# A change to a kernel

A Trainium2 kernel in Tile for eight cores. Each change is traced through the code before it is run; then its result is given, and at the end why.

## The inputs

From the reference program:

~~~python
D_MODEL = 2048
BATCH = 1
SEQ = 256
DEPTH = 1
HEAD_DIM = 128
N_MIX_HEADS = D_MODEL // HEAD_DIM
N_HEADS_A = 4
N_HEADS_B = 6
N_HEADS_C = 6
DILATED_PATTERNS = ((128, 1), (512, 4), (2048, 16))
C_HEADS_PER_PATTERN = N_HEADS_C // len(DILATED_PATTERNS)
OUT_WIDTH = (N_HEADS_A + N_HEADS_B + C_HEADS_PER_PATTERN) * HEAD_DIM
MOBA_BLOCK = 256
MOBA_TOPK = 3
MOBA_Q_CHUNK = 64
SB_Q_BLOCK = 128
ROPE_THETA = 10000.0
MEM_LEN = 256
CROSS_HEADS = 4
CROSS_HEAD_DIM = 128
D_FF = 4 * D_MODEL
RMS_EPS = 1e-6
NEG_INF = -1e30
kernel_name = "hybrid_moba_stickbreak_dilated_block"
_drawn_inputs = setup_float32
def setup_float32(seed: int = 0) -> dict:
    key = jax.random.key(0)
    ks = jax.random.split(key, 17)
    f32 = jnp.float32
    def nrm(k, shape, scale):
        return jax.random.normal(k, shape, f32) * scale
    def gain(k, shape):
        return 1.0 + 0.02 * jax.random.normal(k, shape, f32)
    cw = CROSS_HEADS * CROSS_HEAD_DIM
    return {
        "x": nrm(ks[0], (BATCH, SEQ, D_MODEL), 1.0),
        "mem": nrm(ks[1], (BATCH, MEM_LEN, D_MODEL), 1.0),
        "g_mix": gain(ks[2], (DEPTH, D_MODEL)),
        "w_in": nrm(ks[3], (DEPTH, D_MODEL, 3 * N_MIX_HEADS * HEAD_DIM), D_MODEL ** -0.5),
        "g_out_a": gain(ks[4], (DEPTH, N_HEADS_A * HEAD_DIM)),
        "g_out_b": gain(ks[5], (DEPTH, N_HEADS_B * HEAD_DIM)),
        "g_out_c": gain(ks[6], (DEPTH, C_HEADS_PER_PATTERN * HEAD_DIM)),
        "w_out": nrm(ks[7], (DEPTH, OUT_WIDTH, D_MODEL), OUT_WIDTH ** -0.5),
        "g_cross": gain(ks[8], (DEPTH, D_MODEL)),
        "g_mem": gain(ks[9], (D_MODEL,)),
        "w_cq": nrm(ks[10], (DEPTH, D_MODEL, cw), D_MODEL ** -0.5),
        "w_ckv": nrm(ks[11], (DEPTH, D_MODEL, 2 * cw), D_MODEL ** -0.5),
        "w_co": nrm(ks[12], (DEPTH, cw, D_MODEL), cw ** -0.5),
        "g_mlp": gain(ks[13], (DEPTH, D_MODEL)),
        "w_up": nrm(ks[14], (DEPTH, D_MODEL, D_FF), D_MODEL ** -0.5),
        "w_down": nrm(ks[15], (DEPTH, D_FF, D_MODEL), D_FF ** -0.5),
        "g_final": gain(ks[16], (D_MODEL,)),
    }
def setup_float32(seed=0):
    import zlib
    import numpy as np
    out = dict(_drawn_inputs(seed))
    spreads = {}
    factors = {'g_out_a': 6.711,
     'g_out_b': 5.355,
     'g_out_c': 8.0,
     'g_cross': 8.0,
     'g_mem': 8.0,
     'g_mlp': 10.331,
     'g_final': 8.506}
    for name, (base, spread) in spreads.items():
        noise = np.random.default_rng([zlib.crc32(name.encode()), seed]).standard_normal(out[name].shape)
        drawn = base * np.exp(spread * noise) if base else spread * noise
        out[name] = __import__('jax').numpy.asarray(drawn.astype(out[name].dtype))
    for name, factor in factors.items():
        out[name] = (out[name] * factor).astype(out[name].dtype)
    return out
def setup_inputs():
    return {k: jnp.asarray(v).astype(jnp.bfloat16) for k, v in setup_float32(0).items()}
~~~

## The kernel

This version passes the check below.

~~~python
import numpy as np
import ml_dtypes
from concourse import mybir
import concourse.bass as bass
BF = mybir.dt.bfloat16
F32 = mybir.dt.float32
HF = mybir.dt.float16
U16 = mybir.dt.uint16
AF = mybir.ActivationFunctionType
ALU = mybir.AluOpType
AX = mybir.AxisListType
G8 = [list(range(8))]
ALLC = ("core_a", "core_b", "hbm")
NEG = -1.0e30
EPS = 1e-6
def input_shard_spec():
    return {
        "w_out": (None, None, ALLC),
        "w_cq": (None, ALLC, None),
        "w_ckv": (None, None, ("core_a", "core_b")),
        "mem": (None, "hbm", None),
        "w_co": (None, None, ALLC),
        "w_up": (None, None, ALLC),
        "w_down": (None, ALLC, None),
        "g_cross": (None, ALLC),
        "g_mlp": (None, ALLC),
        "g_final": (ALLC,),
    }
def _tables():
    inv = 1.0 / (10000.0 ** (np.arange(0, 128, 2, dtype=np.float64) / 128))
    ang = np.arange(256, dtype=np.float64)[None, :] * inv[:, None]
    cos = np.concatenate([np.cos(ang)] * 2, 0).astype(np.float32)
    sin = np.concatenate([np.sin(ang)] * 2, 0).astype(np.float32)
    trig = np.zeros((8, 128, 512), np.float32)
    flags = np.zeros((8, 128, 4), np.float32)
    tab = np.zeros((8, 128, 1024), np.float32)
    q = np.arange(256)[:, None]
    k = np.arange(256)[None, :]
    d = q - k
    for c in range(8):
        isA, isB, isC = c < 2, 2 <= c < 5, c >= 5
        if isB:
            trig[c, :, 0:256] = 1.0
            ok = d > 0
        else:
            trig[c, :, 0:256] = cos
            trig[c, :, 256:512] = sin
            ok = d >= 0
            if c == 5:
                ok = ok & (d <= 128)
            if c == 6:
                ok = ok & (d % 4 == 0)
            if c == 7:
                ok = ok & (d % 16 == 0)
        m = np.where(ok, 0.0, NEG).astype(np.float32)
        mt = m.T
        tab[c, :, 0:128] = mt[0:128, 0:128]
        tab[c, :, 128:256] = m[0:128, 0:128]
        if isB:
            kk = np.arange(128)
            tab[c, :, 256:384] = -(kk[:, None] >= kk[None, :]).astype(np.float32)
            tab[c, :, 384:512] = -1.0
        tab[c, :, 512:640] = mt[0:128, 128:256]
        tab[c, :, 640:768] = mt[128:256, 128:256]
        tab[c, :, 768:1024] = m[128:256, :]
        flags[c, :, 0] = float(not isB)
        flags[c, :, 1] = float(isA)
        flags[c, :, 2] = 1.0 - float(isA)
        flags[c, :, 3] = float(isC)
    sel = np.zeros((8, 128, 23), np.float32)
    for c in range(8):
        sel[c, :, 21] = float(c < 4)
        sel[c, :, 22] = float(c >= 4)
        sel[c, :, 20] = (1.0 / 512 if c < 2 else 1.0 / 768) ** 0.5
    for c in range(5):
        for h in range(2):
            sel[c, :, 10 * h + 2 * c + h] = 1.0
    ident = np.eye(128, dtype=np.float32)
    rot = np.zeros((128, 128), np.float32)
    for i in range(64):
        rot[i + 64, i] = -1.0
        rot[i, i + 64] = 1.0
    cst = np.concatenate([ident, rot], 1)
    return trig, np.concatenate([flags, sel], 2), tab, cst
def kernel(tc, ins, outs):
    nc = tc.nc
    V, S, P, T, Q = nc.vector, nc.scalar, nc.gpsimd, nc.tensor, nc.sync
    trig_np, flags_np, tab_np, cst_np = _tables()
    trig_d = nc.inline_tensor(trig_np.astype(np.float16), name="trig_d")
    flags_d = nc.inline_tensor(flags_np, name="flags_d")
    tab_d = nc.inline_tensor(tab_np.astype(ml_dtypes.bfloat16), name="tab_d")
    cst_d = nc.inline_tensor(cst_np.astype(ml_dtypes.bfloat16), name="cst_d")
    ENG = mybir.EngineType
    with tc.sbuf_pool(name="sb", bufs=1) as sb, tc.psum_pool(name="ps", bufs=1) as pp, \
            tc.manual_schedule(engines={ENG.PE, ENG.Activation, ENG.DVE, ENG.Pool, ENG.SP}):
        def st(name, shape, dt=BF, tag=None):
            return sb.tile(shape, dt, name=name, tag=tag or name)
        def acc(name, shape=(128, 512), dt=F32):
            return pp.tile(list(shape), dt, name=name, tag="acc", bufs=6)
        def tps(name, shape, dt=F32):
            return pp.tile(list(shape), dt, name=name, tag="tp", bufs=2)
        def after(load, trigger):
            tc.add_manual_dep(load.ins, trigger.ins.name,
                              mybir.DependencyInfo(mybir.DependencyClass.Sync, mybir.DependencyReason.DATA),
                              reason="load behind an exchange")
        gr = st("gr", [16, 128])
        S.dma_start(out=gr[:], in_=ins["g_mix"][0].rearrange("(c p) -> c p", p=128))
        cst = st("cst", [128, 256])
        S.dma_start(out=cst[:], in_=cst_d[:, :])
        S.preload_act_table_set("natural_log_exp_and_others")
        ident, rot = cst[:, 0:128], cst[:, 128:256]
        xs = st("xs", [128, 2, 2048])
        def load_x(t):
            return [Q.dma_start(out=xs[:, t, k * 1024:(k + 1) * 1024],
                                in_=ins["x"][0, t * 128:(t + 1) * 128, k * 1024:(k + 1) * 1024]) for k in range(2)]
        load_x(0)
        pid = Q.partition_id()
        w_in = ins["w_in"][0].rearrange("(c p) e -> p c e", p=128)
        wq, wk, wv = st("wq", [128, 16, 256]), st("wk", [128, 16, 256]), st("wv", [128, 16, 256])
        def load_win(w, off):
            for i in range(4):
                Q.dma_start(out=w[:, 4 * i:4 * i + 4], in_=w_in[:, 4 * i:4 * i + 4, bass.ds(pid * 256 + off, 256)])
        load_win(wk, 2048)
        trig = st("trig", [128, 512], HF)
        Q.dma_start(out=trig[:], in_=trig_d.rearrange("c p f -> (c p) f")[bass.ds(pid * 128, 128), :])
        load_win(wq, 0)
        flags = st("flags", [128, 27], F32)
        Q.dma_start(out=flags[:], in_=flags_d.rearrange("c p f -> (c p) f")[bass.ds(pid * 128, 128), :])
        tab = st("tab", [128, 1024])
        def load_tab(k):
            return Q.dma_start(out=tab[:, k * 512:(k + 1) * 512],
                               in_=tab_d.rearrange("c p f -> (c p) f")[bass.ds(pid * 128, 128), k * 512:(k + 1) * 512])
        load_tab(0)
        load_x(1)
        load_win(wv, 4096)
        ms = st("ms", [128, 1, 2048])
        wo = st("wo", [128, 12, 256])
        w_out = ins["w_out"][0].rearrange("(c p) e -> p c e", p=128)
        w_ckv = ins["w_ckv"][0].rearrange("(c p) e -> p c e", p=128)
        wkv = st("wkv", [128, 16, 256])
        xc = st("xc", [128, 2, 256])
        gr2 = st("gr2", [32, 128])
        P.dma_start(out=gr2[0:4], in_=ins["g_out_a"][0].rearrange("(c p) -> c p", p=128))
        P.dma_start(out=gr2[4:10], in_=ins["g_out_b"][0].rearrange("(c p) -> c p", p=128))
        P.dma_start(out=gr2[10:12], in_=ins["g_out_c"][0].rearrange("(c p) -> c p", p=128))
        P.dma_start(out=gr2[12:14], in_=ins["g_cross"][0].rearrange("(c p) -> c p", p=128))
        P.dma_start(out=gr2[14:16], in_=ins["g_mlp"][0].rearrange("(c p) -> c p", p=128))
        P.dma_start(out=gr2[16:32], in_=ins["g_mem"].rearrange("(c p) -> c p", p=128))
        zero = st("zero", [128, 512])
        V.memset(zero[:], 0.0)
        wrm = tps("wrm", [128, 512])
        def warm(n):
            for _ in range(n):
                T.matmul(wrm[:], zero[:, 0:128], zero[:], start=True, stop=True)
        warm(8)
        cc1 = st("cc1", [128, 4], F32)
        V.memset(cc1[:, 0:1], EPS)
        V.memset(cc1[:, 1:2], 1.0)
        V.memset(cc1[:, 2:3], float(-0.5 * np.log(128.0)))
        epsc, onec, lsc = cc1[:, 0:1], cc1[:, 1:2], cc1[:, 2:3]
        ones = st("ones", [128, 128])
        V.memset(ones[:], 1.0)
        identh = st("identh", [128, 128], HF)
        def rstd(out, ss, n, bias=None):
            S.activation(out, ss, AF.Ln, bias=epsc, scale=1.0 / n)
            if bias is None:
                S.activation(out, out, AF.Exp, scale=-0.5)
            else:
                S.activation(out, out, AF.Exp, scale=-0.5, bias=bias)
        PCS = [(0, 0, 128), (0, 128, 128), (1, 0, 128), (1, 128, 96), (1, 224, 32)]
        XS = [4, 0, 0, 0, 0]
        E6 = [(0, 0, 256), (1, 0, 128), (1, 128, 96), (1, 224, 32)]
        ev0 = [st(f"ev0{t}", [128, 8, 2], F32) for t in range(2)]
        ev1 = [st(f"ev1{t}", [128, 8, 264], HF) for t in range(2)]
        ev2 = [st(f"ev2{t}", [128, 8, 66], HF) for t in range(2)]
        ev3 = [st(f"ev3{t}", [128, 8, 64], HF) for t in range(2)]
        ev4 = [st(f"ev4{t}", [128, 8, 256]) for t in range(2)]
        ev5 = [st(f"ev5{i}", [128, 8, n + XS[i]]) for i, (t, c0, n) in enumerate(PCS)]
        ev6 = [st(f"ev6{i}", [128, 8, n + (2 if c0 + n == 256 else 0)]) for i, (t, c0, n) in enumerate(E6)]
        ev7 = st("ev7", [128, 8, 128], HF)
        evs = (ev7, *ev0, *ev1, *ev2, *ev3, *ev4, *ev5, *ev6)
        with tc.collective(replica_groups=G8, shared_outs=[e[:] for e in evs], sems=len(evs)) as cc:
            sems = dict(zip([id(e) for e in evs], cc.sems))
            AG = "R p f -> S p R f"
            A2A = "R p S f -> S p R f"
            def xchg(dst, src, **kw):
                sem = sems[id(dst)]
                inc = cc.remote_dma_broadcast_einops(dst[:].bitcast(U16), src[:].bitcast(U16), remote_sem=sem, **kw)
                trig_ = cc.last_trigger
                cc.wait_inc(sem, inc, acquire=[dst[:]])
                return trig_
            gt = st("gt", [128, 48], F32)
            gmix, gmem, gout, gcr, gml = gt[:, 0:16], gt[:, 16:32], gt[:, 32:44], gt[:, 44:46], gt[:, 46:48]
            fS, fA, nfA, fC, fN, fH0, fH1 = (flags[:, i:i + 1] for i in (0, 1, 2, 3, 24, 25, 26))
            junk = st("junk", [128, 512])
            junkv = st("junkv", [128, 512])
            def turn_pe(src, t, dg, g):
                tp = acc("tpx", (128, 4, 128))
                for c in range(4):
                    c2 = g * 4 + c
                    T.matmul(tp[:, c], src[:, t, c2 * 128:(c2 + 1) * 128], dg[:], start=(c == 0), stop=True, skip_group_check=True)
                return tp
            def turn_out(tp, dst, gains, t, g, on_act):
                if gains is None:
                    o = dst[:, g * 4:g * 4 + 4, t * 128:(t + 1) * 128]
                    S.activation(o, tp[:], AF.Copy) if on_act else V.tensor_copy(o, tp[:])
                elif on_act:
                    for c in range(4):
                        S.activation(dst[:, g * 4 + c, t * 128:(t + 1) * 128], tp[:, c], AF.Copy, scale=gains[:, g * 4 + c:g * 4 + c + 1])
                else:
                    V.tensor_tensor(dst[:, g * 4:g * 4 + 4, t * 128:(t + 1) * 128], tp[:],
                                    gains[:, g * 4:g * 4 + 4].unsqueeze(2).to_broadcast([128, 4, 128]), ALU.mult)
            def sq_part(src, t, k, ssq):
                o = k * 1024
                S.activation(junk[:, 0:512], src[:, t, o:o + 512], AF.Square, accum_out=ssq[:, 4 * t + 2 * k:4 * t + 2 * k + 1])
                V.scalar_tensor_tensor(junkv[:, 0:512], src[:, t, o + 512:o + 1024], 1.0, src[:, t, o + 512:o + 1024], ALU.mult, ALU.mult,
                                       accum_out=ssq[:, 4 * t + 2 * k + 1:4 * t + 2 * k + 2])
            ssx = st("ssx", [128, 8], F32)
            rx = st("rx", [128, 2], F32)
            hT = st("hT", [128, 16, 256], HF)
            dgx = [st(f"dgx{t}", [128, 128], HF) for t in range(2)]
            def xscale(t):
                V.tensor_reduce(rx[:, t:t + 1], ssx[:, 4 * t:4 * t + 4], AX.X, ALU.add)
                rstd(rx[:, t:t + 1], rx[:, t:t + 1], 2048.0)
                V.tensor_scalar(dgx[t][:], ident, rx[:, t:t + 1], None, ALU.mult)
            gp = tps("gp", [128, 16], BF)
            T.transpose(gp[:], gr[:], ident[0:16, 0:16])
            sq_part(xs, 0, 0, ssx)
            sq_part(xs, 0, 1, ssx)
            V.tensor_copy(gt[:, 0:16], gp[:])
            warm(5)
            xscale(0)
            tp0 = [turn_pe(xs, 0, dgx[0], g) for g in range(4)]
            for g in range(4):
                turn_out(tp0[g], hT, gmix, 0, g, g == 1)
            V.tensor_copy(identh[:], ident)
            gp1 = tps("gp1", [128, 32], BF)
            T.transpose(gp1[:], gr2[:], ident[0:32, 0:32])
            V.tensor_copy(gt[:, 32:48], gp1[:, 0:16])
            V.tensor_copy(gt[:, 16:32], gp1[:, 16:32])
            kps = {}
            def projk(t, cs):
                if 0 in cs:
                    kps[t] = acc(f"kps{t}", (128, 2, 128))
                for c in cs:
                    for h in range(2):
                        T.matmul(kps[t][:, h], wk[:, c, h * 128:(h + 1) * 128], hT[:, c, t * 128:(t + 1) * 128],
                                 start=(c == 0 and h == 0), stop=(c == 15), skip_group_check=True)
            projk(0, range(16))
            ssm = st("ssm", [128, 4], F32)
            rm = st("rm", [128, 1], F32)
            dgme = st("dgme", [128, 128], HF)
            def rope_mul(pt, nm, a, n, tt=None):
                if tt is None:
                    tt = []
                b = 256 * len(tt)
                tt.append(st(f"t{len(tt)}{nm}", [128, 2, n], HF))
                V.tensor_tensor(tt[-1][:], pt[:], trig[:, b + a:b + a + n].unsqueeze(1).to_broadcast([128, 2, n]), ALU.mult)
                return tt if len(tt) == 2 else rope_mul(pt, nm, a, n, tt)
            def rope_sum(tt, nm, n, scale):
                rp = tps(f"rp{nm}", [128, 2, n])
                T.matmul(rp[:], ident, tt[0][:], start=True, stop=False)
                T.matmul(rp[:], rot, tt[1][:], start=False, stop=True)
                r = st(f"{nm}r", [128, 2, n], HF)
                S.activation(r[:], rp[:], AF.Copy, scale=scale)
                return r
            memT = st("memT", [128, 16, 128], HF, tag="xs")
            qps = {}
            def projq(t, cs):
                if 0 in cs:
                    qps[t] = acc(f"qps{t}", (128, 2, 128))
                for c in cs:
                    for h in range(2):
                        T.matmul(qps[t][:, h], wq[:, c, h * 128:(h + 1) * 128], hT[:, c, t * 128:(t + 1) * 128],
                                 start=(c == 0 and h == 0), stop=(c == 15), skip_group_check=True)
            vps = {}
            vv = st("vv", [128, 2, 2, 128], HF)
            def projv(t, cs):
                if 0 in cs:
                    vps[t] = acc(f"vps{t}", (128, 2, 128))
                for c in cs:
                    T.matmul(vps[t][:], hT[:, c, t * 128:(t + 1) * 128], wv[:, c], start=(c == 0), stop=(c == 15))
            gsel, gown = st("gsel", [128, 2, 10], F32), st("gown", [128, 2], F32)
            def gains():
                V.tensor_tensor(gsel[:], flags[:, 4:24].rearrange("p (h j) -> p h j", h=2),
                                gout[:, 0:10].unsqueeze(1).to_broadcast([128, 2, 10]), ALU.mult)
                V.tensor_reduce(gown[:], gsel[:], AX.X, ALU.add)
                V.tensor_scalar(gown[:], gown[:], fC, None, ALU.add)
            kt = rope_mul(kps[0], "k0", 0, 128)
            projq(0, range(0, 8))
            kr = [rope_sum(kt, "k0", 128, 1.0), None]
            projq(0, range(8, 16))
            qt0 = rope_mul(qps[0], "q0", 0, 128)
            warm(2)
            qr = [rope_sum(qt0, "q0", 128, float(128 ** -0.5)), None]
            sq_part(xs, 1, 0, ssx)
            NB = [128, 256]
            maskT, maskQ = [tab[:, 0:128], tab[:, 512:768]], [tab[:, 128:256], tab[:, 768:1024]]
            negU, negO = tab[:, 256:384], tab[:, 384:512]
            mnb = [st(f"mnb{t}", [128, 2]) for t in range(2)]
            m4 = [st(f"m4{t}", [128, 2], F32) for t in range(2)]
            zc = [st(f"zc{t}", [128, 2, NB[t]], F32) for t in range(2)]
            sp = [st(f"sp{t}", [128, 2, NB[t]], HF) for t in range(2)]
            pT = [st(f"pT{t}", [128, 2, NB[t]], HF) for t in range(2)]
            dgm = [st(f"dgm{t}", [128, 2, 128]) for t in range(2)]
            cfac = [st(f"cfac{t}", [128, 2], F32) for t in range(2)]
            mmin = [st(f"mmin{t}", [128, 2], F32) for t in range(2)]
            sc = [st(f"sc{t}", [128, 2], F32) for t in range(2)]
            pe1 = [st(f"pe1{t}", [128, 264], HF) for t in range(2)]
            os_ = [st(f"os{t}", [128, 2, 128], HF) for t in range(2)]
            sT, sq, lp = [None, None], [None, None], [None, None]
            PS = {}
            def att_sT(t):
                n = NB[t]
                sT[t] = acc(f"sT{t}", (128, 2, n))
                T.matmul(sT[t][:], ident, maskT[t].unsqueeze(1).to_broadcast([128, 2, n]), start=True, stop=False, skip_group_check=True)
                for h in range(2):
                    for b in range(t + 1):
                        T.matmul(sT[t][:, h, b * 128:(b + 1) * 128], kr[b][:, h], qr[t][:, h], start=False,
                                 stop=(h == 1 and b == t), skip_group_check=True)
                V.tensor_scalar(zc[t][:], sT[t][:], 40.0, None, ALU.min)
            def att_se(t):
                S.activation(zc[t][:], zc[t][:], AF.Exp)
            def att_sl(t):
                S.activation(zc[t][:], zc[t][:], AF.Ln, bias=onec)
            def att_sq(t):
                n = NB[t]
                sq[t] = acc(f"sq{t}", (128, 2, n))
                T.matmul(sq[t][:], ident, maskQ[t].unsqueeze(1).to_broadcast([128, 2, n]), start=True, stop=False, skip_group_check=True)
                for h in range(2):
                    for b in range(t + 1):
                        T.matmul(sq[t][:, h, b * 128:(b + 1) * 128], qr[t][:, h], kr[b][:, h], start=False, stop=(h == 1 and b == t), skip_group_check=True)
                pay = V.tensor_reduce(mnb[t][:], sq[t][:], AX.X, ALU.max, negate=True)
                V.tensor_scalar(m4[t][:], mnb[t][:], fS, None, ALU.mult)
                xchg(ev0[t], m4[t], repeat=AG)
                V.tensor_tensor(dgm[t][:], ident.unsqueeze(1).to_broadcast([128, 2, 128]), m4[t][:].unsqueeze(2).to_broadcast([128, 2, 128]), ALU.mult)
                return pay
            def att_sp(t):
                V.scalar_tensor_tensor(sp[t][:], sT[t][:], 60000.0, zc[t][:], ALU.min, ALU.max)
            def att_p(t):
                for b in range(t + 1):
                    T.matmul(sT[t][:, :, b * 128:(b + 1) * 128], ones[:], dgm[t][:], start=False, stop=False, skip_group_check=True)
                T.matmul(sT[t][:], negU, sp[t][:], start=False, stop=(t == 0), skip_group_check=True)
                if t:
                    T.matmul(sT[t][:, :, 0:128], negO, sp[t][:, :, 128:256], start=False, stop=True, skip_group_check=True)
                S.activation(pT[t][:], sT[t][:], AF.Exp)
            def att_v(t):
                S.activation(vv[:, t], vps[t][:], AF.Copy)
            def att_o1(t):
                V.tensor_reduce(mmin[t][:], ev0[t][:, 5:8].rearrange("p r h -> p h r"), AX.X, ALU.min)
                V.tensor_tensor(mmin[t][:], mmin[t][:], m4[t][:], ALU.subtract)
                S.activation(cfac[t][:], mmin[t][:], AF.Exp, scale=fC)
            def att_o2(t):
                lp[t] = tps(f"lp{t}", [128, 2])
                for h in range(2):
                    for b in range(t + 1):
                        T.matmul(lp[t][:, h:h + 1], pT[t][:, h, b * 128:(b + 1) * 128], ones[:, 0:1], start=(h == 0 and b == 0), stop=(b == t), skip_group_check=True)
                o = PS["o", t] = acc(f"o{t}", (128, 2, 128))
                for h in range(2):
                    for b in range(t + 1):
                        T.matmul(o[:, h], pT[t][:, h, b * 128:(b + 1) * 128], vv[:, b, h], start=(h == 0 and b == 0), stop=(b == t), skip_group_check=True)
                pes = pe1[t][:, 256:264].bitcast(F32)
                V.tensor_scalar(sc[t][:], lp[t][:], fA, nfA, ALU.mult, ALU.add)
                V.reciprocal(sc[t][:], sc[t][:])
                V.tensor_tensor(sc[t][:], sc[t][:], cfac[t][:], ALU.mult)
                V.tensor_tensor(pes[:, 2:4], lp[t][:], cfac[t][:], ALU.mult)
            def att_o3(t):
                V.tensor_tensor(os_[t][:], PS["o", t][:], sc[t][:].unsqueeze(2).to_broadcast([128, 2, 128]), ALU.mult)
            def att_send(t):
                pes = pe1[t][:, 256:264].bitcast(F32)
                tp = tps("tpo", [128, 2, 128], HF)
                for h in range(2):
                    T.transpose(tp[:, h], os_[t][:, h], identh[:])
                for h in range(2):
                    S.activation(junk[:, 0:128], os_[t][:, h], AF.Square, scale=fN, accum_out=pes[:, h:h + 1])
                pay = V.tensor_tensor(pe1[t][:, 0:256].rearrange("p (h q) -> p h q", h=2), tp[:],
                                      gown[:].unsqueeze(2).to_broadcast([128, 2, 128]), ALU.mult)
                xchg(ev1[t], pe1[t], repeat=AG)
                return pay
            att_sT(0)
            att_se(0)
            att_sl(0)
            t00 = att_sq(0)
            for i in range(3):
                after(Q.dma_start(out=wo[:, 4 * i:4 * i + 4], in_=w_out[:, 4 * i:4 * i + 4]), t00)
            for k in range(2):
                after(Q.dma_start(out=ms[:, 0, k * 1024:(k + 1) * 1024], in_=ins["mem"][0][:, k * 1024:(k + 1) * 1024]), t00)
            projv(0, range(0, 12))
            att_sp(0)
            sq_part(xs, 1, 1, ssx)
            att_p(0)
            projv(0, range(12, 16))
            gains()
            att_v(0)
            att_o1(0)
            att_o2(0)
            V.tensor_reduce(rx[:, 1:2], ssx[:, 4:8], AX.X, ALU.add)
            rstd(rx[:, 1:2], rx[:, 1:2], 2048.0)
            att_o3(0)
            V.tensor_scalar(dgx[1][:], ident, rx[:, 1:2], None, ALU.mult)
            t10 = att_send(0)
            tp1 = [turn_pe(xs, 1, dgx[1], g) for g in range(4)]
            wcq = st("wcq", [128, 2, 512])
            wco = st("wco", [128, 4, 256])
            wup = st("wup", [128, 16, 1024])
            w_up = ins["w_up"][0].rearrange("(c p) e -> p c e", p=128)
            def load_up(a, b, trigger):
                for c in range(a, b):
                    after(Q.dma_start(out=wup[:, c], in_=w_up[:, c]), trigger)
            def load_cq(trigger):
                after(Q.dma_start(out=wcq[:], in_=ins["w_cq"][0].rearrange("(c p) e -> p c e", p=128)), trigger)
            def load_co(trigger):
                after(Q.dma_start(out=wco[:], in_=ins["w_co"][0].rearrange("(c p) e -> p c e", p=128)), trigger)
            kc, vc, vT = st("kc", [128, 256], HF), st("vc", [128, 256], HF), st("vT", [128, 256], HF)
            pe7 = st("pe7", [128, 8, 128], HF)
            kvt = st("kvt", [128, 256], HF)
            def kvproj(cs):
                if 0 in cs:
                    PS["kv"] = [acc(f"kvp{h}", (128, 128)) for h in range(2)]
                for c in cs:
                    for h in range(2):
                        T.matmul(PS["kv"][h][:], wkv[:, c, h * 128:(h + 1) * 128], memT[:, c], start=(c == 0), stop=(c == 15))
            def kvsend():
                pv = pe7[:].rearrange("p (a l b) t -> p a l b t", a=2, l=2)
                pay = None
                for h in range(2):
                    o, i_ = pv[:, :, h], PS["kv"][h][:].unsqueeze(1).unsqueeze(1).to_broadcast([128, 2, 2, 128])
                    pay = S.activation(o, i_, AF.Copy) if h else V.tensor_copy(o, i_)
                xchg(ev7, pe7, rearrange=A2A)
                return pay
            def kvpick():
                V.tensor_scalar(kvt[:], ev7[:, 0:2].rearrange("p r t -> p (r t)"), fH0, None, ALU.mult)
                V.scalar_tensor_tensor(kc[:], ev7[:, 2:4].rearrange("p r t -> p (r t)"), fH1, kvt[:], ALU.mult, ALU.add)
                P.tensor_scalar(vt2[:, 0], ev7[:, 4:6].rearrange("p r t -> p (r t)"), fH0, None, ALU.mult)
                P.tensor_scalar(vt2[:, 1], ev7[:, 6:8].rearrange("p r t -> p (r t)"), fH1, None, ALU.mult)
                P.tensor_tensor(vT[:], vt2[:, 0], vt2[:, 1], ALU.add)
            vt2 = st("vt2", [128, 2, 256], HF)
            def vturn():
                vp = acc("vtp", (128, 2, 128), HF)
                for j in range(2):
                    T.transpose(vp[:, j], vT[:, j * 128:(j + 1) * 128], identh[:])
                S.activation(vc[:], vp[:].rearrange("p t d -> p (t d)"), AF.Copy)
            Lr = [st(f"Lr{t}", [128, 2], F32) for t in range(2)]
            tl = [st(f"tl{t}", [128, 2], F32) for t in range(2)]
            ss = [st(f"ss{t}", [128, 3], F32) for t in range(2)]
            p16 = [st(f"p16{t}", [128, 3, 256], HF) for t in range(2)]
            x1g = [st(f"x1g{t}", [128, 2, 128], HF) for t in range(2)]
            x1m = [st(f"x1m{t}", [128, 2, 128], F32) for t in range(2)]
            xsq = [st(f"xsq{t}", [128, 2, 128]) for t in range(2)]
            x2 = [st(f"x2{t}", [128, 256], F32) for t in range(2)]
            pe2 = [st(f"pe2{t}", [128, 8, 66], HF) for t in range(2)]
            for t in range(2):
                V.memset(pe2[t][64:128, :, 64:66], 0.0)
            def op1(t):
                e = ev1[t]
                es = e[:, :, 256:264].bitcast(F32)
                mt, msq = (st(f"{n}{t}", [128, 2, 128], HF) for n in ("mix", "msq"))
                mf = mt[:].rearrange("p h t -> p (h t)")
                V.tensor_tensor(mf, e[:, 5, 0:256], e[:, 6, 0:256], ALU.add)
                V.tensor_tensor(mf, mf, e[:, 7, 0:256], ALU.add)
                S.activation(msq[:], mt[:], AF.Square, scale=1.0 / 16)
                PS["mg", t], PS["msq", t] = mt, msq
            def op1b(t):
                es = ev1[t][:, :, 256:264].bitcast(F32)
                V.tensor_reduce(Lr[t][:], es[:, 5:8, 2:4].rearrange("p r s -> p s r"), AX.X, ALU.add)
                V.reciprocal(Lr[t][:], Lr[t][:])
                V.tensor_reduce(ss[t][:, 0:1], es[:, 0:2, 0:2], AX.XY, ALU.add)
                V.tensor_reduce(ss[t][:, 1:2], es[:, 2:5, 0:2], AX.XY, ALU.add)
                rstd(ss[t][:, 0:2], ss[t][:, 0:2], 1.0)
            def op2(t, Rs):
                e = ev1[t]
                if 0 in Rs:
                    PS["pAB", t] = [acc(f"pAB{t}{i}", (128, 256)) for i in range(2)]
                pAB = PS["pAB", t]
                for R in Rs:
                    for h in range(2):
                        T.matmul(pAB[int(R > 1)][:], e[:, R, h * 128:(h + 1) * 128], wo[:, 2 * R + h],
                                 start=(R in (0, 2) and h == 0), stop=(h == 1 and R in (1, 4)))
            def op3a(t):
                pC = PS["pC", t] = acc(f"pC{t}", (128, 2, 256))
                for h in range(2):
                    T.matmul(pC[:, h], PS["mg", t][:, h], woc[:, h], start=(h == 0), stop=True, skip_group_check=True)
            def op3b(t):
                csp = PS["cs", t] = tps("cs", [128, 2])
                for h in range(2):
                    T.matmul(csp[:, h:h + 1], PS["msq", t][:, h], ones[:, 0:1], start=(h == 0), stop=True, skip_group_check=True)
            pcs = [st(f"pcs{t}", [128, 256], HF) for t in range(2)]
            def op4(t):
                S.activation(pcs[t][:], PS["pC", t][:, 0], AF.Copy, scale=Lr[t][:, 0:1])
                V.tensor_tensor(tl[t][:], Lr[t][:], PS["cs", t][:], ALU.mult)
                V.scalar_tensor_tensor(tl[t][:], tl[t][:], 1.0, Lr[t][:], ALU.mult, ALU.mult, accum_out=ss[t][:, 2:3])
                rstd(ss[t][:, 2:3], ss[t][:, 2:3], 1.0)
                V.scalar_tensor_tensor(pcs[t][:], PS["pC", t][:, 1], Lr[t][:, 1:2], pcs[t][:], ALU.mult, ALU.add)
            def op5(t):
                for i in range(2):
                    S.activation(p16[t][:, i], PS["pAB", t][i][:], AF.Copy, scale=ss[t][:, i:i + 1])
            def op6(t):
                V.tensor_scalar(p16[t][:, 2], pcs[t][:], ss[t][:, 2:3], None, ALU.mult)
            def x1a(t):
                x1T = PS["x1T", t] = acc(f"x1T{t}", (128, 2, 128))
                for i in (4, 0, 2, 1):
                    for j in range(2):
                        src = xc[:, t, j * 128:(j + 1) * 128] if i == 4 else p16[t][:, i, j * 128:(j + 1) * 128]
                        T.matmul(x1T[:, j], src, ident if i == 4 else identh[:], start=(i == 4 and j == 0), stop=(i == 1), skip_group_check=True)
                V.tensor_tensor(x1g[t][:], x1T[:], gcr.unsqueeze(2).to_broadcast([128, 2, 128]), ALU.mult)
            def x1s(t):
                S.activation(xsq[t][:], PS["x1T", t][:], AF.Square)
            def xsum(t):
                V.tensor_tensor(x2[t][:], xc[:, t], p16[t][:, 0], ALU.add)
                V.tensor_tensor(x2[t][:], x2[t][:], p16[t][:, 1], ALU.add)
                V.tensor_tensor(x2[t][:], x2[t][:], p16[t][:, 2], ALU.add)
            def x1b(t):
                qp = [acc(f"qp{t}{g}", (128, 2, 128)) for g in range(2)]
                for h in range(4):
                    for j in range(2):
                        T.matmul(qp[h // 2][:, h % 2], wcq[:, j, h * 128:(h + 1) * 128], x1g[t][:, j],
                                 start=(h % 2 == 0 and j == 0), stop=(j == 1), skip_group_check=True)
                s1p = tps("s1p", [64, 2])
                for u in range(2):
                    for j in range(2):
                        T.matmul(s1p[:, u:u + 1], xsq[t][:, j, u * 64:(u + 1) * 64], ones[:, 0:1], start=(u == 0 and j == 0), stop=(j == 1), skip_group_check=True)
                V.tensor_copy(pe2[t][:, 0:4, 0:64], qp[0][:].rearrange("p h (u q) -> p (h u) q", u=2))
                S.activation(pe2[t][:, 4:8, 0:64], qp[1][:].rearrange("p h (u q) -> p (h u) q", u=2), AF.Copy)
                pay = V.tensor_copy(pe2[t][0:64, :, 64:66].bitcast(F32).rearrange("p (h u) o -> p h (u o)", h=4),
                              s1p[:].unsqueeze(1).to_broadcast([64, 4, 2]))
                xchg(ev2[t], pe2[t], rearrange=A2A)
                return pay
            def x1c(t):
                V.tensor_tensor(x1m[t][:], PS["x1T", t][:], gml.unsqueeze(2).to_broadcast([128, 2, 128]), ALU.mult)
            r1 = [st(f"r1{t}", [64, 1], F32) for t in range(2)]
            nm = [st(f"nm{t}", [64, 1], F32) for t in range(2)]
            px = [st(f"px{t}", [64, 256], HF) for t in range(2)]
            lx = [st(f"lx{t}", [128, 64], F32) for t in range(2)]
            pxT = [st(f"pxT{t}", [128, 2, 64], HF) for t in range(2)]
            pe3 = [st(f"pe3{t}", [128, 64], HF) for t in range(2)]
            qc = [st(f"qc{t}", [128, 64], HF) for t in range(2)]
            def cr0(t):
                e = ev2[t]
                qs = tps("qs", [128, 64])
                for R in range(8):
                    T.matmul(qs[:], identh[:], e[:, R, 0:64], start=(R == 0), stop=(R == 7))
                V.tensor_copy(qc[t][:], qs[:])
                V.tensor_reduce(r1[t][:], e[0:64, :, 64:66].bitcast(F32).rearrange("p r o -> p (r o)"), AX.X, ALU.add)
                S.activation(r1[t][:], r1[t][:], AF.Ln, bias=epsc[0:64], scale=1.0 / 2048)
                S.activation(r1[t][:], r1[t][:], AF.Exp, scale=-0.5, bias=lsc[0:64])
            def cr1(t):
                e = ev2[t]
                sx = acc(f"sx{t}", (64, 256))
                T.matmul(sx[:], qc[t][:], kc[:], start=True, stop=True)
                V.reduce_max(nm[t][:], sx[:], axis=AX.X, negate=True)
                V.tensor_tensor(nm[t][:], nm[t][:], r1[t][:], ALU.mult)
                S.activation(px[t][:], sx[:], AF.Exp, bias=nm[t][:], scale=r1[t][:])
            def cr2(t):
                ptp = tps("ptp", [128, 2, 64], HF)
                for j in range(2):
                    T.transpose(ptp[:, j], px[t][:, j * 128:(j + 1) * 128], identh[0:64, 0:64])
                PS["ptp", t] = ptp
            def cr3a(t):
                V.tensor_copy(pxT[t][:], PS["ptp", t][:])
            def cr3(t):
                lb = acc(f"lb{t}", (128, 64))
                for j in range(2):
                    T.matmul(lb[:], ones[:], pxT[t][:, j], start=(j == 0), stop=(j == 1))
                ox = acc(f"ox{t}", (128, 64))
                for j in range(2):
                    T.matmul(ox[:], vc[:, j * 128:(j + 1) * 128], pxT[t][:, j], start=(j == 0), stop=(j == 1))
                V.reciprocal(lx[t][:], lb[:])
                pay = V.tensor_tensor(pe3[t][:], ox[:], lx[t][:], ALU.mult)
                xchg(ev3[t], pe3[t], repeat=AG)
                return pay
            def co(t):
                oT = ev3[t][:].rearrange("p (h u) q -> p h (u q)", h=4)
                x2p = [acc(f"x2p{t}{j}", (128, 128)) for j in range(2)]
                pe4 = st(f"pe4{t}", [128, 256])
                for j in range(2):
                    for h in range(4):
                        T.matmul(x2p[j][:], wco[:, h, j * 128:(j + 1) * 128], oT[:, h], start=(h == 0), stop=(h == 3))
                    pay = V.scalar_tensor_tensor(pe4[:, j * 128:(j + 1) * 128], x2p[j][:], gml[:, j:j + 1], x1m[t][:, j], ALU.mult, ALU.add)
                xchg(ev4[t], pe4, repeat=AG)
                return pay
            ss2 = st("ss2", [128, 2], F32)
            def resid(t):
                oT = ev3[t][:].rearrange("p (h u) q -> p h (u q)", h=4)
                x2q = acc(f"x2q{t}", (128, 256))
                for h in range(4):
                    T.matmul(x2q[:], oT[:, h], wco[:, h], start=(h == 0), stop=(h == 3))
                V.tensor_tensor(x2[t][:], x2[t][:], x2q[:], ALU.add)
                S.activation(junk[:, 0:256], x2[t][:], AF.Square, accum_out=ss2[:, t:t + 1])
            w_dn = ins["w_down"][0].rearrange("(c p) e -> p c e", p=128)
            wdn = []
            gfin = st("gfin", [128, 256])
            def load_down(a, b, gate=None):
                for k in range(a, b):
                    i = k // 2
                    if k % 2 == 0:
                        wdt[i] = st(f"wdn{i}", [128, 2, 2048], tag=("wk", "wq", "wv", "ms")[i])
                    ld = Q.dma_start(out=wdt[i][:, k % 2], in_=w_dn[:, k])
                    if gate is not None:
                        after(ld, gate)
                    wdn.append(wdt[i][:, k % 2])
            wdt = {}
            up = {}
            u2 = [st(f"u2{t}", [128, 8, 128]) for t in range(2)]
            def mlp_up(t, cs):
                if 0 in cs:
                    up[t] = [acc(f"up{t}{b}", (128, 4, 128)) for b in range(2)]
                for c in cs:
                    for f in range(8):
                        T.matmul(up[t][f // 4][:, f % 4], wup[:, c, f * 128:(f + 1) * 128], ev4[t][:, c // 2, (c % 2) * 128:(c % 2) * 128 + 128],
                                 start=(c == 0 and f % 4 == 0), stop=(c == 15), skip_group_check=True)
            def mlp_act(t):
                for b in range(2):
                    ur = st(f"ur{b}", [128, 4, 128], F32)
                    S.activation(ur[:], up[t][b][:], AF.Relu)
                    V.tensor_tensor(u2[t][:, 4 * b:4 * b + 4], ur[:], ur[:], ALU.mult)
            woc = st("woc", [128, 2, 256], HF)
            after(Q.dma_start(out=xc[:], in_=ins["x"][0].rearrange("(t p) d -> p t d", p=128)[:, :, bass.ds(pid * 256, 256)]), t10)
            load_cq(t10)
            for i in range(4):
                if i == 3:
                    after(load_tab(1), t10)
                after(Q.dma_start(out=wkv[:, 4 * i:4 * i + 4], in_=w_ckv[:, 4 * i:4 * i + 4]), t10)
            turn_out(tp1[0], hT, gmix, 1, 0, False)
            turn_out(tp1[1], hT, gmix, 1, 1, True)
            turn_out(tp1[2], hT, gmix, 1, 2, False)
            turn_out(tp1[3], hT, gmix, 1, 3, False)
            for k in range(3):
                S.activation(junk[:], ms[:, 0, k * 512:(k + 1) * 512], AF.Square, accum_out=ssm[:, k:k + 1])
            P.tensor_tensor(woc[:], wo[:, 10:12], gout[:, 10:12].unsqueeze(2).to_broadcast([128, 2, 256]), ALU.mult)
            projk(1, range(0, 16))
            op2(0, range(0, 2))
            op1(0)
            op1b(0)
            S.activation(junk[:], ms[:, 0, 1536:2048], AF.Square, accum_out=ssm[:, 3:4])
            op2(0, range(2, 3))
            kt = rope_mul(kps[1], "k1", 128, 128)
            op3a(0)
            op3b(0)
            projq(1, range(0, 6))
            op4(0)
            op2(0, range(3, 5))
            op5(0)
            op6(0)
            V.tensor_reduce(rm[:], ssm[:], AX.X, ALU.add)
            rstd(rm[:], rm[:], 2048.0)
            V.tensor_scalar(dgme[:], ident, rm[:], None, ALU.mult)
            kr[1] = rope_sum(kt, "k1", 128, 1.0)
            projq(1, range(6, 12))
            x1a(0)
            x1s(0)
            projq(1, range(12, 16))
            mt0 = turn_pe(ms, 0, dgme, 0)
            t20 = x1b(0)
            turn_out(mt0, memT, gmem, 0, 0, False)
            qt1 = rope_mul(qps[1], "q1", 128, 128)
            turn_out(turn_pe(ms, 0, dgme, 1), memT, gmem, 0, 1, True)
            turn_out(turn_pe(ms, 0, dgme, 2), memT, gmem, 0, 2, False)
            kvproj(range(0, 4))
            qr[1] = rope_sum(qt1, "q1", 128, float(128 ** -0.5))
            turn_out(turn_pe(ms, 0, dgme, 3), memT, gmem, 0, 3, True)
            kvproj(range(4, 12))
            att_sT(1)
            kvproj(range(12, 16))
            t7 = kvsend()
            att_se(1)
            t01 = att_sq(1)
            att_sl(1)
            att_sp(1)
            load_co(t7)
            load_up(0, 8, t7)
            att_o1(1)
            att_p(1)
            projv(1, range(0, 10))
            cr0(0)
            projv(1, range(10, 16))
            kvpick()
            att_v(1)
            cr1(0)
            att_o2(1)
            att_o3(1)
            warm(2)
            vturn()
            cr2(0)
            cr3a(0)
            t11 = att_send(1)
            t30 = cr3(0)
            load_up(8, 11, t30)
            warm(6)
            x1c(0)
            xsum(0)
            op2(1, range(0, 1))
            op1(1)
            op1b(1)
            t40 = co(0)
            load_up(11, 14, t40)
            op3a(1)
            op3b(1)
            op4(1)
            op2(1, range(1, 5))
            op5(1)
            op6(1)
            x1a(1)
            x1s(1)
            t21 = x1b(1)
            x1c(1)
            load_up(14, 16, t21)
            mlp_up(0, range(0, 2))
            cr0(1)
            mlp_up(0, range(2, 3))
            cr1(1)
            resid(0)
            mlp_up(0, range(3, 5))
            cr2(1)
            cr3a(1)
            mlp_up(0, range(5, 6))
            t31 = cr3(1)
            load_down(0, 1, t31)
            mlp_up(0, range(6, 9))
            t41 = co(1)
            load_down(1, 8, t41)
            Q.dma_start(out=gfin[:], in_=ins["g_final"][:].partition_broadcast(128))
            mlp_up(0, range(9, 13))
            xsum(1)
            resid(1)
            mlp_up(0, range(13, 16))
            mlp_act(0)
            mlp_up(1, range(0, 16))
            mlp_act(1)
            r2s = st("r2s", [128, 2], F32)
            x3 = st("x3", [128, 2, 256], F32)
            pe5 = [st(f"pe5{i}", [128, 8, n + XS[i]]) for i, (t, c0, n) in enumerate(PCS)]
            pe6 = [st(f"pe6{i}", [128, n + (2 if c0 + n == 256 else 0)]) for i, (t, c0, n) in enumerate(E6)]
            s3 = st("s3", [128, 2, 5], F32)
            V.memset(s3[:], 0.0)
            V.tensor_copy(pe5[0][:, :, 128:132].bitcast(F32), ss2[:].unsqueeze(1).to_broadcast([128, 8, 2]))
            rf = st("rf", [128, 2], F32)
            ot = [st(f"ot{t}", [128, 8, 256], tag=("hT", "xs")[t]) for t in range(2)]
            yps = {}
            def down(i, fs=range(8)):
                t, c0, n = PCS[i]
                if 0 in fs:
                    yps[i] = [acc(f"yp{i}{g}", (128, 4, n)) for g in range(2)]
                for f in fs:
                    wr = wdn[f].rearrange("p (S e) -> p S e", S=8)[:, :, c0:c0 + n]
                    for g in range(2):
                        T.matmul(yps[i][g][:], u2[t][:, f], wr[:, g * 4:(g + 1) * 4], start=(f == 0), stop=(f == 7))
                if 7 in fs:
                    V.tensor_copy(pe5[i][:, 0:4, 0:n], yps[i][0][:])
                    S.activation(pe5[i][:, 4:8, 0:n], yps[i][1][:], AF.Copy)
                    xchg(ev5[i], pe5[i], rearrange=A2A)
            def gather(i):
                t, c0, n = PCS[i]
                ysum = tps(f"ysum{i}", [128, n])
                e = ev5[i]
                for R in range(8):
                    T.matmul(ysum[:], ident, e[:, R, 0:n], start=(R == 0), stop=(R == 7))
                if i == 0:
                    V.tensor_reduce(r2s[:], e[:, :, n:n + 4].bitcast(F32).rearrange("p r o -> p o r"), AX.X, ALU.add)
                    V.tensor_scalar(r2s[:], r2s[:], 1.0 / 2048, EPS, ALU.mult, ALU.add)
                    V.reciprocal(r2s[:], r2s[:])
                sl = slice(c0, c0 + n)
                V.scalar_tensor_tensor(x3[:, t, sl], ysum[:], r2s[:, t:t + 1], x2[t][:, sl], ALU.mult, ALU.add)
                S.activation(junk[:, 0:n], x3[:, t, sl], AF.Square, accum_out=s3[:, t, i:i + 1])
                k = [k for k, (t_, a, m) in enumerate(E6) if t_ == t and a <= c0 < a + m][0]
                a, m = E6[k][1:]
                pay = V.tensor_tensor(pe6[k][:, c0 - a:c0 - a + n], x3[:, t, sl], gfin[:, sl], ALU.mult)
                if c0 + n == 256:
                    V.tensor_reduce(pe6[k][:, m:m + 2].bitcast(F32), s3[:, t], AX.X, ALU.add)
                if c0 + n == a + m:
                    xchg(ev6[k], pe6[k], repeat=AG)
                return pay
            def finish(t, trigger=None):
                es = [(e, c0, n) for e, (t_, c0, n) in zip(ev6, E6) if t_ == t]
                e, c0, n = es[-1]
                V.tensor_reduce(rf[:, t:t + 1], e[:, :, n:n + 2].bitcast(F32).rearrange("p r o -> p (r o)"), AX.X, ALU.add)
                rstd(rf[:, t:t + 1], rf[:, t:t + 1], 2048.0)
                hs = (0, 8) if t == 0 else (0, 4, 8)
                for a, b in zip(hs, hs[1:]):
                    m = (a + 3 * b) // 4
                    for e, c0, n in es:
                        V.tensor_scalar(ot[t][:, a:m, c0:c0 + n], e[:, a:m, 0:n], rf[:, t:t + 1], None, ALU.mult)
                        S.activation(ot[t][:, m:b, c0:c0 + n], e[:, m:b, 0:n], AF.Copy, scale=rf[:, t:t + 1])
                    if t:
                        store(t, a, b)
            def store(t, a, b):
                return Q.dma_start(out=outs[0][0, t * 128:(t + 1) * 128, a * 256:b * 256], in_=ot[t][:, a:b].rearrange("p r e -> p (r e)"))
            down(0)
            down(1)
            gather(0)
            down(2, range(0, 4))
            gather(1)
            down(2, range(4, 8))
            finish(0)
            down(3)
            gather(2)
            down(4)
            gather(3)
            tr6 = gather(4)
            after(store(0, 0, 8), tr6)
            finish(1)
~~~

## The check

Each version is built for the chip and then run in the instruction-level simulator with its race detector on. The run must end, and the outputs must be finite and agree with the reference within bounds. A version can fail by a data race, a semaphore race, a deadlock, NaN or inf, wrong values, a read of memory that it has not written, or a refusal by the build. The simulator fills memory that was never written with NaN and refuses most reads of bytes that still belong to an earlier tile. Tile gives a tile its slot at its first write; tiles of one tag take their slots in the order in which the code first writes them, while other ready work may be reordered; a deadlock over slots is found when the kernel is built.

## Change 1, to the kernel above

~~~diff
--- before.py
+++ after.py
@@ -381,10 +381,10 @@
             att_se(0)
             att_sl(0)
             t00 = att_sq(0)
+            for k in range(2):
+                after(Q.dma_start(out=ms[:, 0, k * 1024:(k + 1) * 1024], in_=ins["mem"][0][:, k * 1024:(k + 1) * 1024]), t00)
             for i in range(3):
                 after(Q.dma_start(out=wo[:, 4 * i:4 * i + 4], in_=w_out[:, 4 * i:4 * i + 4]), t00)
-            for k in range(2):
-                after(Q.dma_start(out=ms[:, 0, k * 1024:(k + 1) * 1024], in_=ins["mem"][0][:, k * 1024:(k + 1) * 1024]), t00)
             projv(0, range(0, 12))
             att_sp(0)
             sq_part(xs, 1, 1, ssx)
@@ -620,79 +620,82 @@
                 if i == 3:
                     after(load_tab(1), t10)
                 after(Q.dma_start(out=wkv[:, 4 * i:4 * i + 4], in_=w_ckv[:, 4 * i:4 * i + 4]), t10)
-            turn_out(tp1[0], hT, gmix, 1, 0, False)
-            turn_out(tp1[1], hT, gmix, 1, 1, True)
-            turn_out(tp1[2], hT, gmix, 1, 2, False)
-            turn_out(tp1[3], hT, gmix, 1, 3, False)
-            for k in range(3):
+            def sq_act(k):
                 S.activation(junk[:], ms[:, 0, k * 512:(k + 1) * 512], AF.Square, accum_out=ssm[:, k:k + 1])
+            for k in range(2):
+                sq_act(k)
+            turn_out(tp1[3], hT, gmix, 1, 3, True)
+            for g in range(3):
+                turn_out(tp1[g], hT, gmix, 1, g, False)
+            sq_act(3)
+            V.scalar_tensor_tensor(junkv[:, 0:512], ms[:, 0, 1024:1536], 1.0, ms[:, 0, 1024:1536], ALU.mult, ALU.mult, accum_out=ssm[:, 2:3])
             P.tensor_tensor(woc[:], wo[:, 10:12], gout[:, 10:12].unsqueeze(2).to_broadcast([128, 2, 256]), ALU.mult)
-            projk(1, range(0, 16))
+            projk(1, range(0, 10))
             op2(0, range(0, 2))
             op1(0)
             op1b(0)
-            S.activation(junk[:], ms[:, 0, 1536:2048], AF.Square, accum_out=ssm[:, 3:4])
-            op2(0, range(2, 3))
-            kt = rope_mul(kps[1], "k1", 128, 128)
-            op3a(0)
-            op3b(0)
-            projq(1, range(0, 6))
-            op4(0)
-            op2(0, range(3, 5))
-            op5(0)
-            op6(0)
             V.tensor_reduce(rm[:], ssm[:], AX.X, ALU.add)
             rstd(rm[:], rm[:], 2048.0)
+            projk(1, range(10, 14))
+            op3a(0)
+            op2(0, range(2, 3))
+            op3b(0)
+            op2(0, range(3, 5))
+            projk(1, range(14, 16))
+            op4(0)
+            op5(0)
             V.tensor_scalar(dgme[:], ident, rm[:], None, ALU.mult)
+            op6(0)
+            mt0 = turn_pe(ms, 0, dgme, 0)
+            mt1 = turn_pe(ms, 0, dgme, 1)
+            projq(1, range(0, 4))
+            x1a(0)
+            turn_out(mt1, memT, gmem, 0, 1, True)
+            turn_out(mt0, memT, gmem, 0, 0, False)
+            x1s(0)
+            mt2 = turn_pe(ms, 0, dgme, 2)
+            t20 = x1b(0)
+            turn_out(mt2, memT, gmem, 0, 2, False)
+            turn_out(turn_pe(ms, 0, dgme, 3), memT, gmem, 0, 3, True)
+            kvproj(range(0, 16))
+            t7 = kvsend()
+            load_co(t7)
+            load_up(0, 2, t7)
+            kt = rope_mul(kps[1], "k1", 128, 128)
+            projq(1, range(4, 16))
             kr[1] = rope_sum(kt, "k1", 128, 1.0)
-            projq(1, range(6, 12))
-            x1a(0)
-            x1s(0)
-            projq(1, range(12, 16))
-            mt0 = turn_pe(ms, 0, dgme, 0)
-            t20 = x1b(0)
-            turn_out(mt0, memT, gmem, 0, 0, False)
             qt1 = rope_mul(qps[1], "q1", 128, 128)
-            turn_out(turn_pe(ms, 0, dgme, 1), memT, gmem, 0, 1, True)
-            turn_out(turn_pe(ms, 0, dgme, 2), memT, gmem, 0, 2, False)
-            kvproj(range(0, 4))
+            cr0(0)
+            kvpick()
+            cr1(0)
             qr[1] = rope_sum(qt1, "q1", 128, float(128 ** -0.5))
-            turn_out(turn_pe(ms, 0, dgme, 3), memT, gmem, 0, 3, True)
-            kvproj(range(4, 12))
             att_sT(1)
-            kvproj(range(12, 16))
-            t7 = kvsend()
+            vturn()
+            cr2(0)
+            cr3a(0)
+            t30 = cr3(0)
+            load_up(2, 4, t30)
             att_se(1)
             t01 = att_sq(1)
             att_sl(1)
+            projv(1, range(0, 8))
             att_sp(1)
-            load_co(t7)
-            load_up(0, 8, t7)
+            x1c(0)
+            t40 = co(0)
+            load_up(4, 10, t40)
+            projv(1, range(8, 16))
             att_o1(1)
             att_p(1)
-            projv(1, range(0, 10))
-            cr0(0)
-            projv(1, range(10, 16))
-            kvpick()
             att_v(1)
-            cr1(0)
             att_o2(1)
             att_o3(1)
-            warm(2)
-            vturn()
-            cr2(0)
-            cr3a(0)
             t11 = att_send(1)
-            t30 = cr3(0)
-            load_up(8, 11, t30)
-            warm(6)
-            x1c(0)
             xsum(0)
+            load_up(10, 14, t11)
+            mlp_up(0, range(0, 4))
             op2(1, range(0, 1))
             op1(1)
             op1b(1)
-            t40 = co(0)
-            load_up(11, 14, t40)
             op3a(1)
             op3b(1)
             op4(1)
@@ -704,15 +707,13 @@
             t21 = x1b(1)
             x1c(1)
             load_up(14, 16, t21)
-            mlp_up(0, range(0, 2))
+            mlp_up(0, range(4, 5))
             cr0(1)
-            mlp_up(0, range(2, 3))
             cr1(1)
             resid(0)
-            mlp_up(0, range(3, 5))
+            mlp_up(0, range(5, 6))
             cr2(1)
             cr3a(1)
-            mlp_up(0, range(5, 6))
             t31 = cr3(1)
             load_down(0, 1, t31)
             mlp_up(0, range(6, 9))
~~~

### Trace

1. Hunks in order.
   - (a) The two `ms` loads move ahead of the three `wo` loads on `Q`, with the same trigger `t00`.
   - (b) Sums of squares of `ms`: ACT takes quarters 0, 1 and 3, and a new Vector instruction takes quarter 2 into `ssm[:, 2:3]` through `junkv`.
   - (c) `turn_out` of `tp1[3]` goes to ACT, the others to Vector.
   - (d) `projk(1)` splits 0–10, 10–14, 14–16. `rm`/`dgme` move earlier, and `rope_mul(kps[1])` moves behind `kvsend`.
   - (e) `mt0..mt3`, `x1a(0)`, `x1b(0)` and `kvproj` are interleaved differently. `projq(1)` splits 0–4, 4–16.
   - (f) `cr0(0)`, `kvpick`, `cr1(0)`, `vturn`, `cr3(0)` and `co(0)` move ahead of most of attention tile 1.
   - (g) `load_up` ranges and triggers change.
   - (h) `warm(2)` and `warm(6)` disappear.
   - (i) `mlp_up(0)` starts before `op2(1)`.

2. Hunk (a). Both loads name `t00`, already assigned by `t00 = att_sq(0)`. `ms` is first written by them. The readers `sq_act(0)` and `turn_pe(ms, ...)` come later in code. `woc` still follows `wo`. Only arrival time changes.

3. Hunk (b). Is every column of `ssm` written before `V.tensor_reduce(rm[:], ssm[:], ...)`? `sq_act(0)`, `sq_act(1)` and `sq_act(3)` write columns 0, 1 and 3, reading 0:512, 512:1024 and 1536:2048. The Vector line reads 1024:1536 and writes column 2. The four quarters cover 2048 elements once each.
   - Both tensor inputs are the same SBUF slice, starting in the same quadrant, so the Vector hang named in the Trainium skill's VectorE page (two SBUF inputs in different quadrants) has no first party here.
   - `junkv` is written only by Vector and `junk` only by ACT. The accumulator output is fp32 in SBUF, and the reduce reading it is a tracked dependency.

4. Hunk (c). `turn_out(tp1[3], hT, gmix, 1, 3, True)` writes `hT[:, 12..15, 128:256]` with `gains[:, 12..15]`. The loop `for g in range(3)` writes chunks 0–11. All sixteen chunks precede `projk(1, range(0, 10))` in code.

5. Ranges of the split groups.
   - `projk(1)`: 0–9, 10–13, 14–15, with only the first holding 0.
   - `projq(1)`: 0–3, 4–15.
   - `projv(1)`: 0–7, 8–15.
   - `op2(0)`: 0–1, 2, 3–4, allocating once.
   - `mlp_up(0)`: 0–3, 4, 5, 6–8, 9–12, 13–15.

   No chunk repeats or is missing. Could another matmul's `start=True` clear an open group? The skill's PSUM page limits the clearing to the bank of that matmul's output, and each `acc` tile fills its own padded bank. `kps[1]` and `qps[1]` stay intact while other tiles are worked on.

6. PSUM `acc`, six slots: does longer life of `kps[1]` and `qps[1]` exhaust them? A strict rotation is excluded by the passing code: `up[0]`'s two tiles lived across seven later allocations (`sx1`, `x2q0`, `lb1`, `ox1`, two `x2p`, `x2q1`), so any released slot serves. Live tiles in code order:
   - after the four `turn_out`: 0; `kps[1]`: 1; `pAB0`: 3; `pC0`: 4; after `op4`, `op5`: 1 (`kps[1]`);
   - `mt0`, `mt1`: 3; `qps[1]`: 4; `x1T0`: 5; two `turn_out`: 3; `mt2`: 4;
   - `x1b(0)` takes `qp00`, `qp01`: 6, namely `kps[1]`, `qps[1]`, `x1T0`, `mt2` and the two `qp`. Exactly six;
   - the two `qp` copies bring 4; `turn_out(mt2)`: 3; `mt3`: 4, then 3; `kvp0`, `kvp1`: 5; `kvsend`: 3.

   The peak fits. Every release needed comes from an instruction earlier in code, so no engine waits on its own later work.

7. Continuing.
   - `rope_mul(kps[1])`: 2; `rope_mul(qps[1])`: 1 (`x1T0`). `sx0`: 2, then 1.
   - `sT1`: 2; `vtp`: 3, then 2; `lb0`, `ox0`: 4, then 2; `sq1`: 3, then 2; `vps1`: 3.
   - `x1c(0)` frees `x1T0`: 2; two `x2p`: 4, then 2; `att_p` and `att_v`: 0; `o1`: 1, then 0.
   - `up[0]`: 2; `pAB1`: 4; `pC1`: 5; after `op4`, `op5`: 2; `x1T1`: 3; `qp`: 5, then 3; `x1c(1)`: 2.
   - Then `sx1`, `x2q0`, `lb1`+`ox1`, `x2p` pair and `x2q1` peak at 4. `up[1]` follows `mlp_act(0)`.

   No exhaustion.

8. PSUM `tp`, two slots. `wrm` held one until its last matmul. With `warm(6)` gone, the last is `warm(2)` before `rope_sum(qt0, ...)`, so the slot frees earlier. From there `cs`, `s1p`, `rpk1`, `qs`, `rpq1`, `ptp` and `tpo` each have their reader before the next allocation. `gp` and `gp1` are earlier and unaltered. Fewer constraints than before.

9. Hunk (f): are operands produced in time?
   - `cr0(0)` reads `ev2[0]`, whose `cc.wait_inc(sem, inc, acquire=[dst[:]])` is in `x1b(0)`.
   - `kvpick()` reads `ev7`, acquired in `kvsend()`, and writes `kc` before `cr1(0)` reads it.
   - `vturn()` reads `vT` from `kvpick` and writes `vc` before `cr3(0)`.
   - `x1c(0)` writes `x1m[0]` before `co(0)`. `PS["x1T", 0]` is still live there, by step 7.
   - `kr[1]` and `qr[1]` are both assigned before `att_sT(1)`.
   - `xsum(0)` still precedes `resid(0)`.

   Every read follows its writer.

10. Attention tile 1. `att_sT`, `att_se`, `att_sq`, `att_sl`, `att_sp`, `att_o1`, `att_p`, `att_v`, `att_o2` keep their mutual order. `sT[1]` accumulates in `att_p` without `start`, and between come `vtp`, `ptp`, `lb`, `ox`, `sq1`, `vps1` and `x2p`, all in other banks. The 2-byte transposes clear bits of their own bank only, by the PSUM page.

11. Exchanges. The order becomes `ev2[0]`, `ev7`, `ev3[0]`, `ev0[1]`, `ev4[0]`, `ev1[1]`. Can two increments meet one wait? `sems[id(dst)]` gives each buffer its own semaphore, used once, and each destination and payload tile is written once. All cores run the same order, so no core's wait precedes a peer's send that depends on it: every send depends only on exchanges earlier in code. Which engine carries `wait_inc` is left out of the printed lines; code order is acyclic for any choice.

12. Hunk (g). Queue order on `Q`: `wco`, `wup` 0–1 (`t7`), 2–3 (`t30`), 4–9 (`t40`), 10–13 (`t11`), 14–15 (`t21`), then `load_down`. Each trigger name is assigned before use. Does a trigger need a later load? `t30` needs `kc`, `vc`, `ev2`. `t40` needs `wco` (`t7`) and `ev3[0]`. `t11` needs attention only. `t21` needs no `wup`, but on the PE it follows `mlp_up(0, range(0, 4))`, which needs `wup` 0–3, under `t7` and `t30`. `mlp_up` 4–8 stands on `t40`, 9 on `t40` and 10–12 on `t11`, 13 on `t11`, 14–15 on `t21`. No cycle.

13. Shared SBUF tags. `memT` on tag `xs` is first written by `turn_out(mt1, ...)`, after the last `xs` reader, `turn_pe(xs, 1, ...)`. The `wdn` tiles on `wk`, `wq`, `wv`, `ms` begin at `load_down(0, 1, t31)`, after `projk(1)`, `projq(1)`, `projv(1)` and `mt3`. `ot[0]` on `hT` follows `projv(1)`. No tile is added, so space is unchanged.

14. Weighing. The riskiest new access is the allocation of `qp` in `x1b(0)` with `kps[1]`, `qps[1]`, `x1T0` and `mt2` live. It closes because `turn_out(mt0, memT, gmem, 0, 0, False)` and its `mt1` twin stand before it, leaving exactly six. No fault was found. The remaining doubt lies in the unseen internals of the exchange helper. The forecast is that the version should pass.

Verdict before the run: it passes the check (chance of passing: 85 in 100).

### Result

The version passed the check.

## Why change 1 passed

A near version deadlocked:

~~~text
concourse.bass_interp.DeadlockException: Deadlock detected!
Tile qp00_648 (needed by I-650, InstMatmult from kernel.py::516) is waiting for a slot of tag 'acc' of pool 'ps' (bufs=6); all of that tag's slots are held by kps1_523, kvp0_638, kvp1_639, qps1_608, tpx_633, x1T0_617.
If the tiles on a line above must be live at the same time, raise bufs= for their tag or give some of them another tag.
Core 0, ins I-651, InstMatmult from kernel.py::516 deadlocked waiting for instruction I-650, InstMatmult from kernel.py::516 to start in instruction I-651
[cut]
~~~

From that version to this one:

~~~diff
--- before.py
+++ after.py
@@ -655,9 +655,8 @@
             x1s(0)
             mt2 = turn_pe(ms, 0, dgme, 2)
-            kvproj(range(0, 4))
             t20 = x1b(0)
             turn_out(mt2, memT, gmem, 0, 2, False)
             turn_out(turn_pe(ms, 0, dgme, 3), memT, gmem, 0, 3, True)
-            kvproj(range(4, 16))
+            kvproj(range(0, 16))
             t7 = kvsend()
             load_co(t7)
~~~

The tightest place is `t20 = x1b(0)`. It needs two `acc` tiles while `kps1`, `qps1`, `x1T0` and `mt2` are live, which is exactly six of `bufs=6`. Two things keep that count. `turn_out(mt1, ...)` and `turn_out(mt0, ...)` stand before `mt2 = turn_pe(ms, 0, dgme, 2)`. `kvproj(range(0, 16))`, whose first chunk allocates `kvp0` and `kvp1`, stands after `x1b(0)`, when the two `qp` tiles and `mt2` have been read.

The near version put `kvproj(range(0, 4))` before `x1b(0)`. Its message lists the six holders as `kps1_523`, `kvp0_638`, `kvp1_639`, `qps1_608`, `tpx_633` and `x1T0_617`, and `qp00_648` waits. Each holder's last access comes after `x1b(0)` in code: `kps1` and `qps1` at their `rope_mul`, `kvp0` and `kvp1` at `kvsend()`, `tpx` (here `mt2`) at `turn_out(mt2, ...)`, `x1T0` at `x1c(0)`. The remaining readers of `kps1`, `tpx` and `x1T0` are Vector instructions behind the Vector copy of `qp[0]` in `x1b(0)`, which needs the stuck `qp00` matmul. The `kvproj` and `projq` matmuls that `kvp0`, `kvp1` and `qps1` still need lie behind that matmul on PE. So nothing frees a slot. The slot rule comes from the message and from `acc`'s `bufs=6`. Tile finds this while building, so no program exists.

The trace in hindsight. The forecast was right. Step 6 decided it: its recount gives 1, 3, 4, 5, 3, 4, 6 up to the two `qp` tiles, then 3 after `kvsend`, and it names the exact four holders. Adding `kvp0` and `kvp1` to those four reproduces the near version's list.

Step 8's list omits `lp1`, which is allocated in `att_o2(1)` and read there before `tpo`, so its conclusion stands.

Step 11 left open which engine carries `wait_inc`. By default it executes nothing and holds no engine; later accesses to the acquired buffer wait. Step 14's doubt about the exchange helper is settled for the simulator by the pass. Nothing was run on a chip.

To carry over. When matmul groups are reordered under manual scheduling, count the live tiles of each PSUM tag at every first write, and check that some holder's last access precedes the new tile in code whenever the count would exceed `bufs`.
